# A change to a kernel

A Trainium2 kernel in raw Bass. Each change is traced through the code before it is run; then its result is given, and at the end why.

## The inputs

From the reference program:

~~~python
D_MODEL = 1024
BATCH = 1
SEQ = 256
DEPTH = 2
DEC_BATCH = 8
DEC_SEQ = 8
PAST_LEN = 2048
PAGE_SIZE = 128
A_HEADS = 8
A_HEAD = 64
A_WIDTH = A_HEADS * A_HEAD
LORA_W = 64
LORA_A = 64
LORA_G = 160
SHIFT_W = 3 * A_WIDTH + LORA_W + LORA_A + LORA_G
A_SPLITS = [A_WIDTH, 2 * A_WIDTH, 3 * A_WIDTH, 3 * A_WIDTH + LORA_W, 3 * A_WIDTH + LORA_W + LORA_A]
GN_EPS_A = 64e-5
B_HEADS = 8
B_DK = 64
B_DV = 128
B_QK = B_HEADS * B_DK
B_V = B_HEADS * B_DV
RET_W = 2 * B_QK + 2 * B_V
RET_CHUNK = 128
ROPE_BASE = 10000.0
GN_EPS_B = 1e-5
IN_W = SHIFT_W + RET_W + 2 * D_MODEL
D_FF = -(-8 * D_MODEL // (3 * 256)) * 256
RMS_EPS = 1e-6
kernel_name = 'hybrid_rwkv7_retention_decoder'
_drawn_inputs = setup_inputs
def setup_inputs(seed: int = 0) -> dict:
    key = jax.random.key(seed)
    ks = jax.random.split(key, 32)
    f32 = jnp.float32
    nrm = lambda k, shape, s: jax.random.normal(k, shape, f32) * s
    gain = lambda k, shape: 1.0 + 0.05 * jax.random.normal(k, shape, f32)
    return {
        'x_prompt': nrm(ks[0], (BATCH, SEQ, D_MODEL), 1.0),
        'x_sample': nrm(ks[1], (DEC_BATCH, DEC_SEQ, D_MODEL), 1.0),
        'state_wkv': nrm(ks[2], (DEPTH, DEC_BATCH, A_HEADS, A_HEAD, A_HEAD), 0.1),
        'state_ret': nrm(ks[3], (DEPTH, DEC_BATCH, B_HEADS, B_DK, B_DV), 0.1),
        'state_shift': nrm(ks[4], (DEPTH, DEC_BATCH, SHIFT_W), 1.0),
        'norm_mix_pre': gain(ks[5], (DEPTH, D_MODEL)),
        'w_in': nrm(ks[6], (DEPTH, D_MODEL, IN_W), D_MODEL ** -0.5),
        'mu_shift': jax.random.uniform(ks[7], (DEPTH, SHIFT_W), f32),
        'w0': jax.random.uniform(ks[8], (DEPTH, A_WIDTH), f32, -6.0, 0.0),
        'lora_w_up': nrm(ks[9], (DEPTH, LORA_W, A_WIDTH), 0.5 * LORA_W ** -0.5),
        'a0': nrm(ks[10], (DEPTH, A_WIDTH), 0.3),
        'lora_a_up': nrm(ks[11], (DEPTH, LORA_A, A_WIDTH), 0.5 * LORA_A ** -0.5),
        'lora_g_up': nrm(ks[12], (DEPTH, LORA_G, A_WIDTH), LORA_G ** -0.5),
        'k_k': 0.85 + 0.02 * jax.random.normal(ks[13], (DEPTH, A_WIDTH), f32),
        'k_a': gain(ks[14], (DEPTH, A_WIDTH)),
        'r_k': nrm(ks[15], (DEPTH, A_HEADS, A_HEAD), 0.1),
        'gn_a_gain': gain(ks[16], (DEPTH, A_WIDTH)),
        'gn_a_bias': nrm(ks[17], (DEPTH, A_WIDTH), 0.02),
        'w_out_a': nrm(ks[18], (DEPTH, A_WIDTH, D_MODEL), A_WIDTH ** -0.5),
        'gn_b_gain': gain(ks[19], (DEPTH, B_V)),
        'gn_b_bias': nrm(ks[20], (DEPTH, B_V), 0.02),
        'w_out_b': nrm(ks[21], (DEPTH, B_V, D_MODEL), B_V ** -0.5),
        'w_o': nrm(ks[22], (DEPTH, D_MODEL, D_MODEL), D_MODEL ** -0.5),
        'norm_mix_post': gain(ks[23], (DEPTH, D_MODEL)),
        'norm_ffn_pre': gain(ks[24], (DEPTH, D_MODEL)),
        'w_ffn_gate': nrm(ks[25], (DEPTH, D_MODEL, D_FF), D_MODEL ** -0.5),
        'w_ffn_up': nrm(ks[26], (DEPTH, D_MODEL, D_FF), D_MODEL ** -0.5),
        'w_ffn_down': nrm(ks[27], (DEPTH, D_FF, D_MODEL), D_FF ** -0.5),
        'norm_ffn_post': gain(ks[28], (DEPTH, D_MODEL)),
    }
def setup_inputs(seed=0):
    import zlib
    import numpy as np
    out = dict(_drawn_inputs(seed))
    spreads = {}
    factors = {'gn_a_bias': 3.285, 'gn_b_bias': 2.971}
    for name, (base, spread) in spreads.items():
        noise = np.random.default_rng([zlib.crc32(name.encode()), seed]).standard_normal(out[name].shape)
        drawn = base * np.exp(spread * noise) if base else spread * noise
        out[name] = __import__('jax').numpy.asarray(drawn.astype(out[name].dtype))
    for name, factor in factors.items():
        out[name] = (out[name] * factor).astype(out[name].dtype)
    return out
~~~

## The kernel

This version passes the check below. Parts that the changes do not touch are left out, as marked.

~~~python
import numpy as np
import concourse.bass as bass
from concourse import mybir
from concourse.alu_op_type import AluOpType as ALU
from contextlib import ExitStack
DEPTH, D, KT = 2, 1024, 8
TP, NSEQ, SEQ_S = 256, 8, 8
TS = NSEQ * SEQ_S
T = TP + TS
HP, C = 4, 64
NST = HP + 1
NCHUNK = TP // C
# ... lines 13 to 19 left out
T_WOA, T_WOB, T_WO, T_GU, T_DOWN, NT = 55, 59, 67, 75, 119, 141
G_WOA, G_WOB, G_WO, G_GU, G_DOWN, NG = 55, 63, 71, 79, 123, 131
RING, EARLY, OPEN = 3, 6, 5
# ... lines 23 to 40 left out
M_X1T, M_X1, M_STRT, M_STR, M_INC, M_LT, M_LOW, M_RST = 0, 64, 128, 256, 384, 512, 576, 832
NMK = M_RST + T
R_D, R_DS, R_DQ, R_DK, R_KE, R_QX, NRC = 0, 2048, 2304, 2816, 2832, 2864, 2928
GAMMA8 = [float((1.0 - 2.0 ** (-5.0 - h)) ** 8) for h in range(8)]
LORA = (0, 4, 1, 5, 2, 6, 3, 7, 8, 9, 10, 11)
ZPLAN = [("za", j) for j in range(6)] + [("act", 0)] + [("za", j) for j in (6, 7)] + [("lora", i) for i in range(4)] + [("za", 8)] \
    + [("lora", i) for i in range(4, 8)] + [("za", 9), ("kk", 0)] + [("lora", i) for i in range(8, 12)] \
# ... lines 48 to 75 stand in the diff
V_AT, A_AT, P_AT = ({op: i + 1 for i, op in enumerate(ops)} for ops in (V_OPS, A_OPS, P_OPS))
SEQ = [("w", 0), ("u", 0), ("ys", 0), ("w", 1), ("u", 1), ("as0", SAMPLE), ("ys", 1), ("w", 2), ("as1", SAMPLE), ("u", 2),
       ("as2", SAMPLE), ("ys", 2), ("as3", SAMPLE), ("w", 3), ("w", SAMPLE), ("u", 3), ("u", SAMPLE), ("ys", 3), ("y", SAMPLE),
       ("s0", SAMPLE), ("s1", SAMPLE), ("s2", SAMPLE), ("s3", SAMPLE)]
V_FIRST = max(j for j, _ in PIECE_AT.values()) + 1
FILL_AFTER = {("w", 0): [("turn", 0)], ("u", 0): [("turn", 1)], ("ys", 0): [("tile", 4)], ("w", 1): [("turn", 2)],
              ("u", 1): [("turn", 3)], ("ys", 1): [("tile", 5)], ("w", 2): [("turn", 4)], ("ys", 2): [("tile", 6)],
              ("as3", SAMPLE): [("turn", 5)], ("w", 3): [("tile", 7)], ("w", SAMPLE): [("turn", 6)], ("u", 3): [("turn", 7)]}
# ... lines 84 to 90 left out
TAIL_USES = [n for n in TAIL if n[0] not in ("s", "gate")]
# ... lines 92 to 109 left out
def program(nc, x_t, wts, pvec, lora, shift0, fixed, rmask, trig, rconst, wkv_st, ret_d, ret_t,
# ... lines 111 to 115 left out
    with ctx:
# ... lines 117 to 121 left out
        def at(name, kb, cols, dt=F32):
            assert kb * KB + cols * 4 <= 126 * KB
            return nc.alloc_sbuf_tensor_at(name, [128, cols], dt, offset=int(arena_base + kb * KB))
# ... lines 125 to 139 left out
        sig, cs, p_in, p_prev, p_inv, a_gate, kk, tmp4 = (at(n, 5 * i, 4 * T) for i, n in enumerate(
            ("sig", "cs", "p_in", "p_prev", "p_inv", "a_gate", "kk", "tmp4")))
        xt, makt, e_sq, m_sq = (at(n, 5 * i, 1280) for i, n in enumerate(("xt", "makt", "e_sq", "m_sq")))
        x_sq, v_st = at("x_sq", 113.75, 1280), at("v_st", 119, 1280)
# ... lines 144 to 158 stand in the diff
        asr = at("asr", 36, 512)
        p_sq = [at("p_sq0", 40, 1280), at("p_sq1", 45, 1280)]
# ... lines 161 to 167 stand in the diff
        cos_sin = at("cos_sin", 113.75, 2 * T)
        rot_tmp = at("rot_tmp", 116.25, T)
        v_tok = at("v_tok", 38, 2560)
        retp = [at("retp", 36, 384), at("retp_last", 123.5, 128)]
# ... lines 172 to 192 left out
        core = [ctx.enter_context(nc.psum_tensor(f"core{i}", [128, 512], F32)) for i in range(5)]
# ... lines 194 to 196 left out
        def bank(g):
# ... lines 198 to 208 left out
        def many(n, *names, unit=1):
            return [Signal(name, n, unit) for name in names]
# ... lines 211 to 243 left out
        ret_upd_evac, = many(2 * HP, "ret_upd_evac")
        state_begun, = many(1, "state_begun")
        lora_done, lora_evac = many(12, "lora_done", "lora_evac")
        kk_sum, kk_max, bonus_sum, mean_a, cent_a, squared_a, var_a, log_a = many(
# ... lines 248 to 254 stand in the diff
        round_p, = many(len(P_OPS), "round_p")
        old_decayed, = many(HP, "old_decayed")
        aside_done, aside_evac = many(len(ASIDE), "aside_done", "aside_evac")
        seq_done, = many(len(SEQ), "seq_done")
# ... lines 259 to 297 left out
        def c4(t):
            return t[:, 0:4 * T].rearrange("p (c t) -> p c t", c=4)
        def ch(t, c, lo=0, hi=T):
            return t[:, c * T + lo:c * T + hi]
        def stream(t, s):
            if s < HP:
                return t[:, s * T:s * T + TP].rearrange("p (m t) -> p m t", m=4)
            return c4(t)[:, :, TP:T]
        def pairs(t, s, w):
            return t[:, s * 4 * w:(s + 1) * 4 * w].rearrange("p (m c) -> p m c", m=4)
        def step_mats(t, c, w):
# ... lines 309 to 314 stand in the diff
            return t.rearrange("p m (a c) -> p m a c", a=2)[:, :, i, :]
        def gate_of(j):
            return ch((s_gate, s_ga, s_gb)[(j - T_GATE) // 8], (j - T_GATE) % 8)
# ... lines 318 to 323 left out
        def bc(ap, axis, n):
            shape = list(ap.shape)
            return ap.unsqueeze(axis).broadcast_to(shape[:axis] + [n] + shape[axis:])
        ident, blk, pick, ones = (fx[:, o:o + 128] for o in (F_ID, F_BLK, F_PICK, F_ONES))
        i2 = fx[:, F_I2:F_I2 + C]
# ... lines 329 to 335 left out
        def kind(s, o):
            return o + C * (s == HP)
        def made(layer, op):
            if op in V_AT:
                return round_v(layer, V_AT[op])
            return round_a(layer, A_AT[op])
        def emptied(layer, job):
            name, lv, s = job
# ... lines 344 to 347 left out
        def round_bank(job):
            return banks[(JOB_AT[job] - 1) % ROUND_BANKS]
        block = ctx.enter_context(nc.Block())
        @block.sync
        def _(sp):
# ... lines 353 to 361 left out
            def swaps(layer):
                sp.wait_ge(*round_v(layer, len(V_OPS)))
                sp.wait_ge(*round_p(layer, len(P_OPS)))
                sp.dma_start(cos_sin[:, :], trig).then_inc(trig_loaded.sem, 16)
                for i in range(4):
                    to, of = 32 * i, 32 * (i ^ 1)
                    sp.dma_start(qk_rot[to:to + 32, :], qk_raw[of:of + 32, :]).then_inc(qk_swapped.sem, 16)
# ... lines 369 to 377 left out
        def _(pool):
            def plus_one(t, s):
                return pool.tensor_tensor(pairs(t, s, C), pairs(t, s, C), bc(i2, 1, 4), ALU.add)
            def by_seq(t):
                return t.rearrange("p m (s t) -> p m s t", s=NSEQ)
            pool.memset(h_hi[:, 8 * T:].bitcast(F32), 0.0).then_inc(pad_ready, 1)
# ... lines 384 to 389 stand in the diff
                        pool.wait_ge(*made(layer, op))
                        plus_one(xt, s).then_inc(round_p.sem, 1)
                    elif name == "x":
# ... lines 393 to 399 stand in the diff
                    elif name == "p":
                        pool.wait_ge(*made(layer, ("m", 0, s)))
                        if lv >= 3:
                            pool.wait_ge(*round_done(layer, JOB_AT["e", lv - 2, s]))
                        pool.tensor_tensor(pairs(p_sq[lv % 2], s, C), pairs(m_sq, s, C), mask(M_LOW + C * (lv - 1)), ALU.mult)\
                            .then_inc(round_p.sem, 1)
# ... lines 406 to 413 stand in the diff
                    steps[0] += 1
                    ins.then_inc(pool_step.sem, 1)
                def rotate(i):
                    if i in (0, HP):
                        both = cos_sin[:, :].rearrange("p (a t) -> p a t", a=2)
                        link(pool.tensor_tensor(both, both, bc(root[:, :], 1, 2), ALU.mult))
# ... lines 420 to 423 left out
                    pool.tensor_tensor(ch(qk_rot, i), ch(qk_rot, i), rot_tmp[:, :], ALU.add).then_inc(rotated.sem, 1)
# ... lines 425 to 430 left out
                pool.wait_ge(*seq_done(layer, SEQ_AT["as3", SAMPLE]))
                for h in range(HP):
                    s3 = s0_st[:, h * 512:(h + 1) * 512].rearrange("p (s c) -> p s c", s=NSEQ)
                    pool.tensor_tensor(s3, s3, bc(seq_decay[:, h * NSEQ:(h + 1) * NSEQ], 2, C), ALU.mult).then_inc(old_decayed.sem, 1)
                for i in range(6, 8):
                    rotate(i)
                for i in range(HP):
                    pool.wait_ge(*squared_a(layer, i + 1))
                    pool.tensor_tensor(ch(y_a, i), ch(y_a, i), ch(g_a, i), ALU.mult).then_inc(y_gated.sem, 1)
                for hp in range(HP):
                    pool.wait_ge(*v_summed(layer, hp + 1))
                    if hp == 0:
                        pool.wait_ge(*seq_done(layer, SEQ_AT["s3", SAMPLE]))
# ... lines 444 to 448 left out
                    pool.tensor_tensor(v_cent[hp % 2][:, 512:640].rearrange("p (a d) -> p a d", a=1),
                                       v_sample(hp).rearrange("p (a d) -> p a d", a=1), bc(sums[:, 4:5], 2, 128), ALU.add).then_inc(v_centred.sem, 1)
                assert steps[0] == POOL_STEPS, steps
        @block.scalar
        def _(act):
            act.dma_start(pv[:, :].rearrange("p (d n) -> p d n", d=DEPTH), pvec.rearrange("d p n -> p d n")).then_inc(vec_loaded, 16)
            act.dma_start(fx[:, :], fixed).then_inc(fixed_loaded, 16)
            def load_consts(layer):
                act.dma_start(lora_w[:, :], lora[layer]).then_inc(lora_loaded.sem, 16)
                act.dma_start(shift_in[:, :], shift0[layer]).then_inc(shift_loaded.sem, 16)
                act.dma_start(mk[:, :], rmask).then_inc(mask_loaded.sem, 16)
# ... lines 460 to 465 left out
            made = [0]
            def high_all(upto):
                while made[0] <= min(upto, DEPTH * NT - 1):
# ... lines 469 to 472 left out
                    act.activation(w_hi[n % RING][:, :], w_raw[n % RING][:, :], ACT.Copy).then_inc(hi_ready.sem, 1)
                    made[0] += 1
            def open_x(layer, k, gain, ready):
                for c in range(KT):
                    ready(c)
                    act.activation(ch(h_hi, c), ch(x, c), ACT.Copy, scale=vec_of(layer)(gain, c)).then_inc(h_high.sem, 1)
# ... lines 479 to 489 left out
            for layer in range(DEPTH):
# ... lines 491 to 505 left out
                def x_root(k):
                    act.wait_ge(*x_partial(layer, k))
                    act.activation(acc[:, :], core[0][:, 0:T], ACT.Copy).then_inc(x_parted.sem, 1)
# ... lines 509 to 522 left out
                def lora_out(n):
                    i = LORA[n]
                    act.wait_ge(*lora_done(layer, n + 1))
                    ps = core[n % 5][:, 0:T]
# ... lines 527 to 532 left out
                    ins.then_inc(lora_evac.sem, 1)
                def keys(_):
                    act.wait_ge(*zs_ready(layer, 7))
                    for i in range(HP):
                        act.activation(ch(kk, i), ch(zs, 3 + i), ACT.Copy, scale=vec("k_k", i)).then_inc(kk_made.sem, 1)
                    act.wait_ge(*kk_made(layer, HP))
                    act.activation(tmp4[:, :], kk[:, :], ACT.Square).then_inc(kk_sq.sem, 1)
# ... lines 540 to 542 left out
                def qk(j):
                    act.wait_ge(*finished(layer, j))
                    high(j + RING)
                    act.activation(ch(qk_raw, j - T_QK), bank(j)[:, 0:T], ACT.Copy).then_inc(dense_evac_a.sem, 1)
# ... lines 547 to 559 left out
                act.wait_ge(*b_ready(layer, 1))
                act.dma_start(s0_st[:, :], wkv_st[layer]).then_inc(s0st_loaded.sem, 16)
                def values(j):
# ... lines 563 to 567 left out
                    act.activation(v_f[(j - T_V) % len(v_f)][:, :], bank(j)[:, 0:T], ACT.Copy).then_inc(v_feat.sem, 1)
                for i, slot in enumerate(ROUNDS, 1):
                    for job in map(named, slot.split()):
                        if not on_act(job):
                            continue
                        name, lv, s = job
# ... lines 574 to 581 stand in the diff
                        act.activation(to, round_bank(job)[:, 0:256].rearrange("p (m c) -> p m c", m=4), ACT.Copy).then_inc(round_a.sem, 1)
                    if i in PIECE_AT and PIECE_AT[i][1][1] == KT:
                        values(T_V + PIECE_AT[i][0])
                def turned_values(h):
                    act.wait_ge(*v_turned(layer, h + 1))
                    vt = v_tok[:, 0:2048].rearrange("p (b c) -> p b c", b=2)
                    act.activation(vt[:, :, h * 128:(h + 1) * 128], core[4][:, 0:256].rearrange("p (b c) -> p b c", b=2), ACT.Copy)
                    own = slice(C * (h % 2), C * (h % 2) + C)
                    act.activation(v_sample(h // 2)[own], core[4][own, 256:384], ACT.Copy).then_inc(v_tok_ready.sem, 1)
                def aside(name, c):
                    act.wait_ge(*aside_done(layer, ASIDE_AT[name, c]))
                    b, o = seq_place(name, c)
                    ps = banks[b][:, o:o + 256].rearrange("p (m c) -> p m c", m=4)
# ... lines 595 to 602 left out
                    act.activation(to, ps, ACT.Copy).then_inc(aside_evac.sem, 1)
# ... lines 604 to 617 left out
                act.wait_ge(*seq_evac(layer, EVAC_AT["u", SAMPLE]))
# ... lines 619 to 621 left out
                act.dma_start(wkv_p[layer], s_st[:, :]).then_inc(wkvp_stored.sem, 16)
                act.wait_ge(*seq_evac(layer, EVAC_AT["y", SAMPLE]))
# ... lines 624 to 632 left out
                for what, i in TAIL:
# ... lines 634 to 638 left out
                    elif what == "mean":
                        act.wait_ge(*cent_a(layer, i + 1))
                        act.activation(ch(sq_a, i), ch(y_a, i), ACT.Square).then_inc(squared_a.sem, 1)
# ... lines 642 to 649 left out
                act.activation(sq_a[:, :], sq_a[:, :], ACT.Exp, scale=-0.5).then_inc(root_a.sem, 1)
                act.wait_ge(*seq_evac(layer, EVAC_AT["s3", SAMPLE]))
# ... lines 652 to 694 left out
                for i in range(8):
                    if i % 2 == 0:
                        act.wait_ge(*yb_done(layer, i // 2 + 1))
                    act.activation(ch(h_hi, i), o_of(i), ACT.Copy).then_inc(yb_high.sem, 1)
                    high(T_WOA + 2 + i // 2)
                high(T_WO + 2 - 1)
                def project_out(before, after, group0, gain, k):
                    for c in range(8):
# ... lines 703 to 705 left out
                        act.activation(ch(sq8_mixed if k == 1 else sq8, c), bank(g)[:, 0:T], ACT.Square).then_inc(y_squared.sem, 1)
                        act.activation(ch(y_out, c), bank(g)[:, 0:T], ACT.Copy, scale=vec(gain, c)).then_inc(dense_evac_a.sem, 1)
# ... lines 708 to 742 left out
        def _(dve):
# ... lines 744 to 760 left out
            for layer in range(DEPTH):
                vec = vec_of(layer)
                steps = [0]
                def link(ins):
                    steps[0] += 1
                    ins.then_inc(dve_step.sem, 1)
                    dve.wait_ge(*dve_step(layer, steps[0]))
# ... lines 768 to 776 left out
                def norm_add(k, added, lows, after=None):
# ... lines 778 to 793 left out
                    for i, (lo, hi) in enumerate(X_GROUPS):
# ... lines 795 to 797 left out
                        dve.tensor_tensor(xs, xs, y, ALU.add).then_inc(added.sem, 1)
# ... lines 799 to 815 left out
                def shifted(j):
# ... lines 817 to 819 left out
                    dve.tensor_tensor(z[:, 1 + TP:ZW].rearrange("p (s t) -> p s t", s=NSEQ)[:, :, 1:],
                        *(t[:, TP:T].rearrange("p (s t) -> p s t", s=NSEQ) for t in (bank(j), root)), ALU.mult).then_inc(dense_evac_v.sem, 1)
# ... lines 822 to 828 left out
                    dve.scalar_tensor_tensor(ch(zs, j, TP, T).rearrange("p (s t) -> p s t", s=NSEQ), seqs(diff), vec("mu", j), seqs(z),
                        ALU.mult, ALU.add).then_inc(zs_ready.sem, 1)
# ... lines 831 to 836 left out
                dve.wait_ge(*lora_evac(layer, 8))
# ... lines 838 to 851 left out
                zk, zr, zv = (zs[:, o * T:(o + 4) * T] for o in (3, 7, 11))
                dve.wait_ge(*kk_sq(layer, 1))
                dve.wait_ge(*lora_evac(layer, 8))
# ... lines 855 to 858 left out
                for i in range(HP):
                    dve.scalar_tensor_tensor(ch(bonus, i), ch(zr, i), vec("r_k", i), ch(zk, i), ALU.mult, ALU.mult).then_inc(bonus_in.sem, 1)
                    dve.wait_ge(*bonus_in(layer, i + 1))
                dve.wait_ge(*exp_ready(layer, 1))
                pi4, pp4, pn4 = c4(p_in), c4(p_prev), c4(p_inv)
                link(dve.tensor_copy(chunk_decay[:, :].rearrange("p (h m) -> p h m", h=HP), pi4[:, :, C - 1:TP:C]))
                link(dve.tensor_copy(seq_decay[:, :].rearrange("p (h s) -> p h s", h=HP), pi4[:, :, TP + SEQ_S - 1:T:SEQ_S]))
                def both(out_of, a, b, last=True):
                    for lo, hi, s0, s1 in ((0, TP, 0, HP), (TP, T, HP, NST)):
                        u, v = (t[:, :, lo:hi].rearrange("p h (m c) -> p h m c", c=C) for t in (a, b))
                        ins = dve.tensor_tensor(out_of(s0, s1), u, v, ALU.mult)
# ... lines 870 to 884 stand in the diff
                for i in range(HP):
                    dve.wait_ge(*bonus_sum(layer, i + 1))
                    dve.tensor_tensor(ch(bonus, i), core[i][:, 0:T], ch(zv, i), ALU.mult).then_inc(bonus_out.sem, 1)
# ... lines 888 to 897 stand in the diff
                        low(layer, T_V + LOW_AT[i])
                    if on_act(job):
                        continue
                    name, lv, s = job
# ... lines 902 to 913 stand in the diff
                            masked(m_sq, p64, kind(s, M_STR))
                    elif name == "e":
                        masked(e_sq, p64, M_LT)
                    else:
                        t = pairs(xt if name == "dt" else x_sq, s, C)
                        dve.tensor_tensor(t, t, p64, ALU.subtract).then_inc(round_v.sem, 1)
                dve.wait_ge(*round_v(layer, len(V_OPS)))
# ... lines 921 to 934 left out
                def after_step(step):
# ... lines 936 to 938 left out
                    if name == "w":
                        if c == 0:
                            dve.tensor_copy(h4(w), pv64("w'", c)).then_inc(seq_evac.sem, 1)
                        else:
                            dve.wait_ge(*aside_evac(layer, ASIDE_AT["w'", c]))
                            dve.tensor_tensor(h4(w), pv64("w", c), h4(w_vs if c == SAMPLE else w_v), ALU.add).then_inc(seq_evac.sem, 1)
                    elif name == "u":
                        dve.tensor_scalar(h4(u), pv64("u", c), -1.0, None, ALU.mult).then_inc(seq_evac.sem, 1)
                        if c == SAMPLE:
                            dve.wait_ge(*seq_evac(layer, EVAC_AT["u", SAMPLE]))
                    elif name == "ys":
# ... lines 950 to 955 left out
                        else:
                            link(dve.tensor_tensor(h4(s_st), pv64("s", c), h4(s_v), ALU.add))
                        dve.tensor_tensor(h4(s_st), h4(s_st), decay, ALU.mult).then_inc(seq_evac.sem, 1)
                        y = c4(y_a)[:, :, c * C:(c + 1) * C]
                        dve.tensor_tensor(y, y, pv64("y", c), ALU.add).then_inc(seq_evac.sem, 1)
                    elif name == "as3":
                        dve.tensor_copy(asr[:, :], core[2][:, :]).then_inc(seq_evac.sem, 1)
                        for h in range(2):
                            spread(h, v_exp, pairs(v_st, HP, C)[:, h, :])
# ... lines 965 to 971 stand in the diff
                        st = s0_st[:, h * 512:(h + 1) * 512]
                        dve.wait_ge(*old_decayed(layer, h + 1))
                        for q in range(2):
                            part = st[:, 256 * q:256 * q + 256]
                            link(dve.tensor_tensor(part, part, of_v[q][:, 0:256], ALU.add))
                            ins = dve.tensor_tensor(part, part, of_u[q][:, 0:256], ALU.add)
# ... lines 978 to 981 left out
                def gate_bonus(i):
                    dve.scalar_tensor_tensor(ch(bonus, i), ch(bonus, i), vec("gna_b", i), ch(g_a, i), ALU.add, ALU.mult).then_inc(bonus_gated.sem, 1)
# ... lines 984 to 989 left out
                def gate(j):
                    dve.wait_ge(*finished(layer, j))
                    dve.tensor_tensor(gate_of(j), bank(j)[:, 0:T], root[:, :], ALU.mult).then_inc(dense_evac_v.sem, 1)
                def make_qexp(hp):
                    dve.wait_ge(*rotated(layer, hp + 1))
                    q4 = bc(ch(qk_rot, hp, TP, T).rearrange("p (j t) -> p j t", j=4), 2, 4)
                    m4 = bc(rc_small[:, R_QX - R_DQ:NRC - R_DQ].rearrange("p (a t) -> p a t", a=4), 1, 4)
                    dve.tensor_tensor(q_exp[:, :].rearrange("p (j a t) -> p j a t", j=4, a=4), q4, m4, ALU.mult).then_inc(qexp_ready.sem, 1)
                    dve.wait_ge(*qexp_ready(layer, hp + 1))
                for what, i in TAIL_V:
# ... lines 1000 to 1005 left out
                    elif what == "mean":
                        ps = core[TAIL_USES.index((what, i)) % 2][:, 0:T]
                        dve.wait_ge(*mean_a(layer, i + 1))
                        dve.scalar_tensor_tensor(ch(y_a, i), ps, -1.0 / C, ch(y_a, i), ALU.mult, ALU.add).then_inc(cent_a.sem, 1)
# ... lines 1010 to 1028 left out
                def finish_ya(i):
# ... lines 1030 to 1036 left out
                    split(ch(ya_hi, i), ch(ya_lo, i), ch(y_a, i)).then_inc(ya_ready.sem, 1)
# ... lines 1038 to 1116 left out
                for g in range(G_WOA, G_WOB):
                    dve.wait_ge(*finished(layer, g))
                    t = ch(s_ga, g - G_WOA)
                    dve.tensor_tensor(t, bank(g)[:, 0:T], t, ALU.mult).then_inc(dense_evac_v.sem, 1)
# ... lines 1121 to 1132 left out
                for c in range(8):
                    g = G_WOB + c
                    dve.wait_ge(*finished(layer, g))
                    dve.tensor_tensor(tmp1[:, :], bank(g)[:, 0:T], ch(s_gb, c), ALU.mult).then_inc(dense_evac_v.sem, 1)
# ... lines 1137 to 1147 left out
                for q in range(FK // 2):
                    g = G_GU + 4 * q
                    for i, t in ((0, silu_g[0]), (2, silu_g[1]), (1, up_g[0]), (3, up_g[1])):
                        dve.wait_ge(*finished(layer, g + i))
                        dve.tensor_tensor(t[:, :], bank(g + i)[:, 0:T], root[:, :], ALU.mult).then_inc(dense_evac_v.sem, 1)
# ... lines 1153 to 1163 left out
                made = [T_DOWN + EARLY]
# ... lines 1165 to 1172 left out
        def _(pe):
            pe.wait_ge(fixed_loaded, 16)
            pe.wait_ge(pad_ready, 2)
            for layer in range(DEPTH):
                def mm(out, lhsT, rhs, start=True, stop=True):
                    return pe.matmul(out, lhsT, rhs, start=start, stop=stop)
                def open_bank(g):
# ... lines 1180 to 1185 left out
                    elif g == T_GATE + 6:
                        pe.wait_ge(*seq_evac(layer, EVAC_AT["s3", SAMPLE]))
# ... lines 1188 to 1218 left out
                def x_sum(k, half):
                    pe.wait_ge(*x_squared(layer, (k - 1) * KT + 4 * half + 4))
# ... lines 1221 to 1228 left out
                def opening(j0, g0, high, ready, first, order):
                    for k, i, *rest in order:
# ... lines 1231 to 1237 left out
                        whole, lo, both = bank(g)[:, 0:T], rest == ["low"], rest == []
# ... lines 1239 to 1254 left out
                def lora_mm(n):
# ... lines 1256 to 1259 left out
                    if n >= 5:
                        pe.wait_ge(*lora_evac(layer, n - 4))
                    ps, c = core[n % 5][:, 0:T], (i % 4) * 128
# ... lines 1263 to 1274 left out
                for what, i in ZPLAN:
# ... lines 1276 to 1280 left out
                    elif what == "sum":
                        pe.wait_ge(*kk_sq(layer, 1))
                        pe.wait_ge(*lora_evac(layer, 12))
# ... lines 1284 to 1293 left out
                def halves(out, lhsT, rhs, start=True, stop=True):
                    mm(out[0:C], lhsT[0:C], rhs[0:C], start, stop)
                    return mm(out[C:2 * C], lhsT[C:2 * C], rhs[C:2 * C], start, stop)
                def across(out, lhsT, rhs, start=True, stop=True):
                    mm(out[C:2 * C], lhsT[0:C], rhs[0:C], start, stop)
                    return mm(out[0:C], lhsT[C:2 * C], rhs[C:2 * C], start, stop)
                waited = {}
                def need(signal):
                    sem, value = signal
                    if waited.get(sem.name, -1) < value:
                        pe.wait_ge(sem, value)
                        waited[sem.name] = value
                def operands(job):
                    name, lv, s = job
                    if name == "e":
                        need(masked_by_pool(layer, "p", lv, s) if lv else made(layer, ("m", 0, s)))
                        need(made(layer, ("dt", lv - 1, s)) if lv else masked_by_pool(layer, "xt", 0, s))
                    elif name in ("dt", "d"):
                        need(made(layer, ("e", lv, s)))
                        need(made(layer, ("d", lv - 1, s)) if lv else masked_by_pool(layer, "x", 0, s))
                    elif name in ("tk", "tb") and s == HP:
# ... lines 1315 to 1320 stand in the diff
                    b128 = slice((4 * s + m) * 128, (4 * s + m + 1) * 128)
                    b64 = slice((4 * s + m) * C, (4 * s + m + 1) * C)
                    of = slice(m * C, (m + 1) * C)
                    ps, ps64 = bank[:, m * 128:(m + 1) * 128], bank[:, of]
# ... lines 1325 to 1340 stand in the diff
                        return turned(ps64, x_sq[:, b64], e_sq[:, b64])
                    return halves(ps64, e_sq[:, b64], x_sq[:, b64])
                pe.wait_ge(*bonus_out(layer, HP))
                for i, slot in enumerate(ROUNDS, 1):
                    pair = [named(t) for t in slot.split()]
                    for job in pair:
                        n = JOB_AT[job] - 1
                        if n >= ROUND_BANKS:
                            need(emptied(layer, JOBS[n - ROUND_BANKS]))
                        elif n == len(core):
                            pe.wait_ge(*evacuated_by(layer, T_V - 1))
# ... lines 1352 to 1359 stand in the diff
                def turn(h):
                    pe.wait_ge(*v_feat(layer, h + 1))
                    if h:
# ... lines 1363 to 1384 left out
                for name, c in SEQ:
                    w, u = (wu_s, wu_s) if c == SAMPLE else (w_st, u_st)
                    def mat(t, h, w):
                        return step_mats(t, c, w)[:, h, :]
                    def out(what, h):
                        b, o = seq_place(what, c)
                        return banks[b][:, o + h * C:o + (h + 1) * C]
                    def col(t, h):
                        return t[:, h * C:(h + 1) * C]
                    def beside(h):
                        for what, cc in BESIDE.get((name, c), []):
                            b, o = seq_place(what, cc)
                            ps = banks[b][:, o + h * C:o + (h + 1) * C]
# ... lines 1398 to 1401 left out
                            else:
                                ins = across(ps, step_mats(tok, cc, 128)[:, h, 0:C], step_mats(v_st, cc, C)[:, h, :])
# ... lines 1404 to 1407 left out
                        if first > 1:
                            pe.wait_ge(*aside_evac(layer, first - 1))
                    if name in ("as0", "as1", "as2", "as3"):
# ... lines 1411 to 1417 stand in the diff
                            if s % 2 == 0:
                                beside(s // 2)
                            ins = halves(o3[:, :, toks], col(s0_st, h * NSEQ + s), a3[:, :, toks])
                        done(ins)
                    elif name == "w":
                        if c == SAMPLE:
                            evac("as3", c)
                            pe.wait_ge(*aside_evac(layer, ASIDE_AT["y'", SAMPLE]))
                        elif c:
                            evac("ys", c - 1)
# ... lines 1428 to 1436 stand in the diff
                    elif name == "u":
                        evac("w", c)
                        for h in range(HP):
                            beside(h)
                            ins = halves(out("u", h), mat(xt, h, C), col(w, h))
                        done(ins)
                    elif name in ("ys", "y"):
                        evac("u", c)
# ... lines 1445 to 1451 stand in the diff
                            for h in range(HP):
                                ins = halves(out("s", h), mat(tok, h, 128)[:, C:2 * C], col(u, h))
                        done(ins)
# ... lines 1455 to 1459 left out
                def sample_state(h):
# ... lines 1461 to 1466 left out
                    tk = step_mats(tok, SAMPLE, 128)[:, h, :]
# ... lines 1468 to 1473 left out
                for what, i in TAIL:
# ... lines 1475 to 1484 left out
                    ps = core[use % 2][:, 0:T]
                    if what == "mean":
                        if i == 0:
                            evac("y", SAMPLE)
                        mm(ps, blk, ch(y_a, i)).then_inc(mean_a.sem, 1)
                    else:
                        pe.wait_ge(*squared_a(layer, i + 1))
                        mm(ps, blk, ch(sq_a, i)).then_inc(var_a.sem, 1)
# ... lines 1493 to 1519 left out
                for hp in range(HP):
# ... lines 1521 to 1538 left out
                    for u in range(2):
                        for j in range(4):
                            of = slice((2 * j + u) * 128, (2 * j + u + 1) * 128)
# ... lines 1542 to 1552 left out
                    for par in range(2):
                        ps, s2 = core[3 + par], st[:, par * 384:(par + 1) * 384]
                        mm(ps[:, 0:TP], vc[par], s2[:, 0:TP], True, False)
                        mm(ps[:, 128:TP], vc[2 + par], s2[:, TP:384], False, True)
                    both = core[3][:, TP:TP + 2 * TS]
                    mm(both, vc[4], sts[:, :], True, False)
                    mm(both, cross[:, :], rc_small[:, hp * 128:(hp + 1) * 128], False, True).then_inc(mixed.sem, 1)
# ... lines 1560 to 1615 left out
def constants():
# ... lines 1617 to 1641 left out
    for lv in range(1, 5):
# ... lines 1643 to 1662 left out
    j, of, tok = p // 32, p % 32 // 16, p // 32 * 16 + p % 16
# ... lines 1664 to 1673 left out
def layout(v):
# ... lines 1675 to 1701 left out
    last = lg[:, 128:].reshape(DEPTH, 32, 4, 128).transpose(0, 2, 1, 3).reshape(DEPTH, 128, 128)
# ... lines 1703 to 1739 left out
~~~

## The check

Each version is built for the chip and then run in the instruction-level simulator with its race detector on. The run must end, and the outputs must be finite and agree with the reference within bounds. A version can fail by a data race, a semaphore race, a deadlock, NaN or inf, wrong values, a read of memory that it has not written, or a refusal by the build. The simulator fills memory that was never written with NaN and refuses most reads of bytes that still belong to an earlier tile.

## Change 1, to the kernel above

~~~diff
--- before.py
+++ after.py
@@ -48,28 +48,27 @@
     + [("za", j) for j in range(10, 13)] + [("sum", 0)] + [("za", 13), ("za", 14)]
 SAMPLE = NCHUNK
 FLIP = (1, 2, 3)
-ROUNDS = ("vt0", "mt0 mx1", "mt1 mx2", "mt2 mx3", "mt3 kt0", "m0 kt1", "m1 kt2", "m2 kt3", "m3 e01", "mt4 e02", "e00 e03",
-          "m4 kt4", "tb0 dt01", "d01 tk0", "dt00 dt02", "d00 dt03", "d02 e11", "d03 tk1", "e10 e12", "e04 dt11", "dt10 e13",
-          "d10 dt12", "d11 tk2", "d12 dt13", "d13 e21", "e20 e22", "dt04 tk3", "d04 e23", "dt20 dt21", "d20 dt22", "d21 dt23",
-          "d22 tk4", "d23 e31", "e30 e32", "e14 vt1", "dt30 e33", "d30 dt31", "d31 dt32", "d32 dt33", "d33 vt2", "e40 e41",
-          "dt14 e42", "tb1 vt3", "dt40 e43", "tb2 dt41", "tb3 dt42", "tb4 vt4", "dt43")
+ROUNDS = ("vt0 vt4", "ma1 mx1", "mb1 mx2", "ma2 mx3", "mb2 ka0", "ma3 kb0", "mb3 ka1", "kb1 m1", "ka2 m2", "ma0 kb2", "mb0 ka3",
+          "kb3 m3", "m0 e01", "mt4 e02", "m4 e03", "e00 dt01", "d01 dt02", "d02 dt03", "dt00 e11", "d03 e12", "d00 e13", "e04 kt4",
+          "e10 dt11", "d11 dt12", "d12 dt13", "dt04 tk4", "dt10 e21", "d13 e22", "d10 e23", "d04 vt1", "e20 dt21", "d21 dt22", "d22 dt23",
+          "e14 vt2", "dt20 e31", "d23 e32", "d20 e33", "e30 dt31", "d31 dt32", "d32 dt33", "dt30 e41", "d33 e42", "d30 e43", "e40 dt41",
+          "dt14 dt42", "tb4 dt43", "dt40 vt3")
 THIRDS = ((0, 3), (3, 6), (6, 8))
-PIECE_AT = {at: (n // 3, THIRDS[n % 3]) for n, at in enumerate((2, 5, 8, 12, 16, 20, 24, 28, 32, 37, 42, 48))}
-LOW_AT = {10: 1, 18: 2, 30: 3, 42: 4}
+PIECE_AT = {at: (n // 3, THIRDS[n % 3]) for n, at in enumerate((4, 8, 12, 15, 19, 22, 26, 29, 33, 37, 40, 44))}
+LOW_AT = {12: 1, 20: 2, 31: 3, 42: 4}
 ROUND_BANKS = 6
-MASKS = ("xt0", "x1", "xt1", "x2", "xt2", "x3", "xt3", "x0", "p10", "p20", "p11", "p21", "p12", "p22", "p13", "p23", "xt4", "x4",
-         "p14", "k4", "b4", "kt0", "kt1", "p31", "p30", "p32", "p33", "kt2", "p41", "p40", "p42",
-         "p43", "kt3", "kt4")
+MASKS = ("x1", "xt1", "x2", "xt2", "x3", "xt3", "xt0", "p11", "p12", "x0", "p13", "xt4", "p10", "x4", "k4", "p21", "p22", "p23",
+         "p20", "p14", "b4", "kt0", "kt1", "p31", "p32", "p33", "p30", "kt2", "p41", "p42", "p43", "p40", "kt3", "kt4")
 def named(text):
     name = text.rstrip("0123456789")
     ns = [int(t) for t in text[len(name):]]
     return name, ns[0] if len(ns) == 2 else 0, ns[-1]
 def on_act(job):
     name, lv, s = job
-    return name in ("vt", "kt", "tk", "tb") or (name == "e" and lv > 0) or (name == "m" and s in FLIP)
+    return name in ("vt", "kt", "ka", "kb", "tk", "tb") or (name == "e" and lv > 0) or (name == "m" and s in FLIP)
 JOBS = [named(t) for slot in ROUNDS for t in slot.split()]
 JOB_AT = {j: i + 1 for i, j in enumerate(JOBS)}
-PARTS = {"mt": ("xt", "mrb"), "m": ("x", "m"), "mx": ("x",)}
+PARTS = {"mt": ("xt", "mrb"), "ma": ("xt_a", "mrb_a", "tok_a"), "mb": ("xt", "mrb", "tok_b"), "m": ("x", "m"), "mx": ("x",)}
 V_OPS = [(part, lv, s) for name, lv, s in JOBS if not on_act((name, lv, s)) for part in PARTS.get(name, (name,))]
 A_OPS = [j for j in JOBS if on_act(j)]
 P_OPS = [named(t) for t in MASKS]
@@ -144,15 +143,15 @@
         zpad = at("zpad", 40, ZA * ZW)
         tok = at("tok", 50, 2560)
         lora_w = at("lora_w", 60, 1152)
-        ar = at("ar", 60, 2560)
-        b_st, k_st = at("b_st", 70, 1280), at("k_st", 75, 1280)
+        rai = at("rai", 60, 7680)
+        rb, a_st, k_st, eye = (rai[:, o:o + n] for o, n in ((0, 2560), (2560, 1280), (3840, 1280), (5120, C)))
         zs = at("zs", 80, ZA * T)
         mrb, mrk = at("mrb", 83.75, 1280), at("mrk", 88.75, 1280)
         diff = at("diff", 104, ZW)
         g_a, bonus = at("g_a", 99, 1280), at("bonus", 104, 1280)
         shift_in = at("shift_in", 125, ZA * NSEQ)
         mk = at("mk", 109, NMK)
-        w_st, u_st, s_st = at("w_st", 80, 256), at("u_st", 81, 256), at("s_st", 82, 256)
+        w_st, u_st, s_st = at("w_st", 80.25, 256), at("u_st", 81.25, 256), at("s_st", 82.25, 256)
         s0_st = at("s0_st", 24, 2048)
         v_f = [at("v_f0", 32, T), at("v_f1", 33.25, T), at("v_f2", 34.5, T), at("v_f3", 48, T)]
         wu_s = at("wu_s", 98, 256)
@@ -161,7 +160,7 @@
         k_dec, b_dec = at("k_dec", 36, 256), at("b_dec", 37, 256)
         w_v, s_v, w_vs = (at(n, kb, 256) for n, kb in (("w_v", 94), ("s_v", 95), ("w_vs", 96)))
         v_exp, u_exp = [at("v_exp0", 20, 256), at("v_exp1", 21, 256)], [at("u_exp0", 22, 256), at("u_exp1", 23, 256)]
-        y_a, sq_a = at("y_a", 70, 1280), at("sq_a", 75, 1280)
+        y_a, sq_a = at("y_a", 75, 1280), at("sq_a", 70, 1280)
         ret0 = [at("ret0_first", 0, 1024), at("ret0_rest", 20, 3072)]
         rc_small = at("rc_small", 4, NRC - R_DQ)
         qk_rot = at("qk_rot", 10, 8 * T)
@@ -248,7 +247,7 @@
             HP, "kk_sum", "kk_max", "bonus_sum", "mean_a", "cent_a", "squared_a", "var_a", "log_a")
         kk_root, root_a = many(1, "kk_root", "root_a")
         kk_made, bonus_gated, y_gated = many(HP, "kk_made", "bonus_gated", "y_gated")
-        k_ready, b_ready = many(1, "k_ready", "b_ready")
+        k_ready, b_ready, eye_ready = many(1, "k_ready", "b_ready", "eye_ready")
         round_done, = many(len(JOBS), "round_done")
         round_v, = many(len(V_OPS), "round_v")
         round_a, = many(len(A_OPS), "round_a")
@@ -309,6 +308,12 @@
             if c == SAMPLE:
                 return pairs(t, HP, w)
             return t[:, 0:HP * 4 * w].rearrange("p (s m c) -> p s m c", s=HP, m=4)[:, :, c, :]
+        def two(t, s, half, w):
+            return t[:, (4 * s + 2 * half) * w:(4 * s + 2 * half + 2) * w].rearrange("p (m c) -> p m c", m=2)
+        def row(s, m, n):
+            j = 4 * s + m
+            d = 2560 - C * j
+            return rai[:, 2 * C * j:2 * C * j + n * d].rearrange("p (x d) -> p x d", x=n)[:, :, 0:C]
         def h4(t, w=C):
             return t[:, 0:4 * w].rearrange("p (m c) -> p m c", m=4)
         def ar_of(t, i):
@@ -384,6 +389,8 @@
             pool.memset(h_lo[:, 8 * T:].bitcast(F32), 0.0).then_inc(pad_ready, 1)
             pool.wait_ge(fixed_loaded, 16)
             for layer in range(DEPTH):
+                pool.wait_ge(*lora_evac(layer, len(LORA)))
+                pool.tensor_copy(eye[:, :], i2).then_inc(eye_ready.sem, 1)
                 for op in P_OPS:
                     name, lv, s = op
                     if name == "xt":
@@ -393,7 +400,7 @@
                         pool.wait_ge(*made(layer, op))
                         plus_one(x_sq, s).then_inc(round_p.sem, 1)
                     elif name == "kt":
-                        pool.wait_ge(*made(layer, op))
+                        pool.wait_ge(*made(layer, op if s == HP else ("kb", 0, s)))
                         for t, o in ((makt, M_STRT), (mrk, M_INC)):
                             ins = pool.tensor_tensor(pairs(t, s, C), pairs(t, s, C), mask(kind(s, o)), ALU.mult)
                         ins.then_inc(round_p.sem, 1)
@@ -406,8 +413,8 @@
                     else:
                         if name == "k":
                             pool.wait_ge(*b_ready(layer, 1))
-                        t, dec = (k_st, k_dec) if name == "k" else (b_st, b_dec)
-                        pool.tensor_tensor(by_seq(h4(dec)), by_seq(pairs(t, s, C)),
+                        of, dec = (pairs(k_st, s, C), k_dec) if name == "k" else (ar_of(pairs(rb, s, 128), 1), b_dec)
+                        pool.tensor_tensor(by_seq(h4(dec)), by_seq(of),
                                            bc(seq_decay[:, :].rearrange("p (h s) -> p h s", h=HP), 3, SEQ_S), ALU.mult).then_inc(round_p.sem, 1)
                 steps = [0]
                 def link(ins):
@@ -574,8 +581,14 @@
                         act.wait_ge(*round_done(layer, JOB_AT[job]))
                         if name == "kt":
                             p128 = round_bank(job)[:, :].rearrange("p (m c) -> p m c", m=4)
-                            act.activation(pairs(makt, s, C), ar_of(p128, 0), ACT.Copy)
-                            act.activation(pairs(mrk, s, C), ar_of(p128, 1), ACT.Copy).then_inc(round_a.sem, 1)
+                            act.activation(pairs(mrk, s, C), ar_of(p128, 0), ACT.Copy)
+                            act.activation(pairs(makt, s, C), ar_of(p128, 1), ACT.Copy).then_inc(round_a.sem, 1)
+                            continue
+                        if name in ("ka", "kb"):
+                            p192, half = round_bank(job)[:, 0:384].rearrange("p (m x c) -> p m x c", m=2, x=3), name == "kb"
+                            act.activation(two(mrk, s, half, C), p192[:, :, 0, :], ACT.Copy)
+                            act.activation(two(makt, s, half, C), p192[:, :, 1, :], ACT.Copy)
+                            act.activation(two(tok, s, half, 128)[:, :, 0:C], p192[:, :, 2, :], ACT.Copy).then_inc(round_a.sem, 1)
                             continue
                         to = {"vt": pairs(v_st, s, C), "m": pairs(m_sq, s, C), "e": pairs(e_sq, s, C),
                               "tk": pairs(tok, s, 128)[:, :, 0:C], "tb": pairs(tok, s, 128)[:, :, C:2 * C]}[name]
@@ -870,15 +883,15 @@
                         if s0 == 0 or last:
                             link(ins)
                     return ins
-                def in_ar(i):
+                def in_rb(i):
                     def out(s0, s1):
-                        t = ar[:, s0 * 512:s1 * 512].rearrange("p (h m a c) -> p h m a c", a=2, c=C, m=4 if s0 == 0 else 1)
+                        t = rb[:, s0 * 512:s1 * 512].rearrange("p (h m a c) -> p h m a c", a=2, c=C, m=4 if s0 == 0 else 1)
                         return t[:, :, :, i, :]
                     return out
                 def in_st(t):
                     return lambda s0, s1: t[:, s0 * 256:s1 * 256].rearrange("p (h m c) -> p h m c", c=C, m=4 if s0 == 0 else 1)
                 low(layer, T_QK + 4)
-                both(in_ar(1), c4(zr), pi4)
+                both(in_rb(0), c4(zr), pi4)
                 low(layer, T_QK + 5)
                 both(in_st(k_st), c4(zk), pn4, last=False).then_inc(k_ready.sem, 1)
                 low(layer, T_QK + 6)
@@ -888,10 +901,10 @@
                 dve.wait_ge(*kk_root(layer, 1))
                 link(dve.scalar_tensor_tensor(kk[:, :], kk[:, :], KK_SCALE ** 0.5, tmp4[:, :], ALU.mult, ALU.mult))
                 low(layer, T_QK + 7)
-                both(in_ar(0), c4(kk), pp4)
+                both(in_st(a_st), c4(kk), pp4)
                 low(layer, T_V)
                 link(dve.tensor_tensor(a_gate[:, :], kk[:, :], a_gate[:, :], ALU.mult))
-                both(in_st(b_st), c4(a_gate), pn4, last=False).then_inc(b_ready.sem, 1)
+                both(in_rb(1), c4(a_gate), pn4, last=False).then_inc(b_ready.sem, 1)
                 dve.wait_ge(*b_ready(layer, 1))
                 for i, job in ((i, named(t)) for i, slot in enumerate(ROUNDS, 1) for t in slot.split()):
                     if i in LOW_AT and named(ROUNDS[i - 1].split()[0]) == job:
@@ -902,12 +915,17 @@
                     dve.wait_ge(*round_done(layer, JOB_AT[job]))
                     p128 = round_bank(job)[:, :].rearrange("p (m c) -> p m c", m=4)
                     p64 = round_bank(job)[:, 0:256].rearrange("p (m c) -> p m c", m=4)
-                    a_part, r_part = ar_of(p128, 0), ar_of(p128, 1)
+                    p192 = round_bank(job)[:, 0:384].rearrange("p (m x c) -> p m x c", m=2, x=3)
                     def masked(dst, src, m):
                         return dve.tensor_tensor(pairs(dst, s, C), src, mask(m), ALU.mult).then_inc(round_v.sem, 1)
                     if name == "mt":
-                        masked(xt, a_part, M_X1T)
-                        masked(mrb, r_part, kind(s, M_INC))
+                        masked(xt, ar_of(p128, 1), M_X1T)
+                        masked(mrb, ar_of(p128, 0), kind(s, M_INC))
+                    elif name in ("ma", "mb"):
+                        half = name == "mb"
+                        for t, x_, o in ((xt, 1, M_X1T), (mrb, 0, M_INC)):
+                            dve.tensor_tensor(two(t, s, half, C), p192[:, :, x_, :], bc(mk[:, o:o + C], 1, 2), ALU.mult).then_inc(round_v.sem, 1)
+                        dve.tensor_copy(two(tok, s, half, 128)[:, :, C:2 * C], p192[:, :, 2, :]).then_inc(round_v.sem, 1)
                     elif name in ("m", "mx"):
                         masked(x_sq, p64, M_X1)
                         if name == "m":
@@ -965,7 +983,7 @@
                     elif name == "y":
                         y = c4(y_a)[:, :, TP:T]
                         dve.wait_ge(*aside_evac(layer, ASIDE_AT["y'", c]))
-                        link(dve.tensor_tensor(y, y, ar_of(h4(asr, 128), 1), ALU.add))
+                        link(dve.tensor_tensor(y, y, ar_of(h4(asr, 128), 0), ALU.add))
                         dve.tensor_tensor(y, y, pv64("y", c), ALU.add).then_inc(seq_evac.sem, 1)
                     elif name in ("s0", "s1", "s2", "s3"):
                         h = int(name[1])
@@ -1315,6 +1333,8 @@
                         need(masked_by_pool(layer, "k" if name == "tk" else "b", 0, s))
                     elif name != "vt":
                         need(b_ready(layer, 1))
+                        if name in ("ma", "mb", "ka", "kb"):
+                            need(eye_ready(layer, 1))
                 def product(job, m):
                     name, lv, s = job
                     bank = round_bank(job)
@@ -1325,16 +1345,19 @@
                     turned = across if s in FLIP else halves
                     if name == "vt":
                         return across(ps64, stream(zs[:, 11 * T:15 * T], s)[:, m, :], i2)
-                    if name == "mt":
-                        return halves(ps, b_st[:, b64], ar[:, b128])
-                    if name == "kt":
-                        return across(ps, k_st[:, b64], ar[:, b128])
+                    b_of = rb[:, b128][:, C:2 * C]
+                    if name in ("ma", "mb", "ka", "kb"):
+                        ps192 = bank[:, m % 2 * 192:(m % 2 + 1) * 192].rearrange("p (x c) -> p x c", x=3)
+                        return halves(ps192, b_of, row(s, m, 3)) if name[0] == "m" else across(ps192, k_st[:, b64], row(s, m, 3))
+                    if name in ("mt", "kt"):
+                        ps128 = ps.rearrange("p (x c) -> p x c", x=2)
+                        return halves(ps128, b_of, row(s, m, 2)) if name == "mt" else across(ps128, k_st[:, b64], row(s, m, 2))
                     if name == "tk":
-                        return across(ps64, k_dec[:, of] if s == HP else k_st[:, b64], i2)
+                        return across(ps64, k_dec[:, of], i2)
                     if name == "tb":
-                        return halves(ps64, b_dec[:, of] if s == HP else b_st[:, b64], i2)
+                        return halves(ps64, b_dec[:, of], i2)
                     if name in ("m", "mx"):
-                        return (across if name == "mx" else halves)(ps64, ar[:, b128][:, 0:C], b_st[:, b64])
+                        return (across if name == "mx" else halves)(ps64, a_st[:, b64], b_of)
                     if name == "e":
                         return turned(ps64, (p_sq[lv % 2] if lv else m_sq)[:, b64], xt[:, b64])
                     if name == "dt":
@@ -1352,8 +1375,11 @@
                         operands(job)
                     for m in range(4):
                         for job in pair:
-                            ins = product(job, m)
-                            if m == 3:
+                            half = job[0] in ("ma", "mb", "ka", "kb")
+                            if half and m >= 2:
+                                continue
+                            ins = product(job, m + 2 * (job[0] in ("mb", "kb")))
+                            if m == (1 if half else 3):
                                 ins.then_inc(round_done.sem, 1)
                     if i in PIECE_AT:
                         piece(T_V + PIECE_AT[i][0], *PIECE_AT[i][1])
@@ -1411,7 +1437,7 @@
                         h = int(name[2])
                         if h == 0:
                             pe.wait_ge(*s0st_loaded(layer, 1))
-                        a3 = mat(ar, h, 128).rearrange("p (a t) -> p a t", a=2)
+                        a3 = row(SAMPLE, h, 2)
                         o3 = core[2][:, h * 128:(h + 1) * 128].rearrange("p (a t) -> p a t", a=2)
                         for s in range(NSEQ):
                             toks = slice(s * SEQ_S, (s + 1) * SEQ_S)
@@ -1428,9 +1454,9 @@
                         for h in range(HP):
                             beside(h)
                             if c == SAMPLE:
-                                ins = halves(out("w", h), asr[:, h * 128:h * 128 + C], i2)
+                                ins = halves(out("w", h), asr[:, h * 128 + C:h * 128 + 2 * C], i2)
                             elif c:
-                                ins = halves(out("w", h), mat(ar, h, 128)[:, 0:C], col(s_st, h))
+                                ins = halves(out("w", h), mat(a_st, h, C), col(s_st, h))
                             else:
                                 ins = across(out("w'", h), mat(makt, h, C), mat(v_st, h, C))
                         done(ins)
@@ -1445,7 +1471,7 @@
                         for h in range(HP):
                             state = c not in (0, SAMPLE)
                             if state:
-                                halves(out("y", h), col(s_st, h), mat(ar, h, 128)[:, C:2 * C], True, False)
+                                halves(out("y", h), col(s_st, h), mat(rb, h, 128)[:, 0:C], True, False)
                             beside(h)
                             ins = halves(out("y", h), col(u, h), mat(mrb, h, C), not state, True)
                         if name == "ys":
~~~

### Trace

**Step 1. Hunks in order.**
- Schedule: `ROUNDS` has 47 slots, with jobs `ma`, `mb`, `ka`, `kb` for s 0 to 3; `PIECE_AT`, `LOW_AT`, `MASKS`, `on_act` and `PARTS` follow.
- Memory: `rai` at 60 KB holds `rb`, `a_st`, `k_st`, `eye`; `w_st`, `u_st`, `s_st` move by 0.25 KB; `y_a` and `sq_a` swap.
- `eye_ready` is new; helpers `two` and `row` are new.
- Pool: a copy into `eye`, a new `kt` wait, a new source for `b_dec`.
- ACT: `kt` parts exchanged; `ka`/`kb` evacuate three parts.
- DVE: `in_rb`, `a_st`, exchanged `mt` parts, `ma`/`mb`, index 0 of `asr`.
- PE: the `eye_ready` need, new products, the half-job loop, and operands of `as`, `w` and `ys`.

**Step 2. Does `row` name the right columns?** With j = 4s + m, d = 2560 − 64j, and the slice starts at 128j. x = 0 gives column 128j, which is r of `rb`. x = 1 gives 2560 + 64j, which is `a_st` block j. x = 2 gives 5120, which is `eye`. At j = 0 the addresses are 0, 2560, 5120; at j = 7 they are 896, 3008, 5120; at j = 16 with n = 2 they are 2048 and 3584. The end is 128j + 3d = 7680 − 64j at most, inside `rai`. The partition step is untouched, so the operand is legal.

**Step 3. What lies under `rai`?** Bytes used reach column 5184: 60 KB + 20.25 KB = 80.25 KB. `rb` is 60–70, `a_st` 70–75, `k_st` 75–80, `eye` 80–80.25. The declared rest, up to 90 KB, is never addressed. `eye` falls on the first 64 columns of `zs` chunk 0, a lora input (k starts at chunk 3). Could Pool overwrite it under a lora matmul? `pool.wait_ge(*lora_evac(layer, len(LORA)))` comes first, and each evacuation follows its matmul. `i2` is covered by `fixed_loaded`. PE reads `eye` only after `need(eye_ready(layer, 1))`, and `waited` is reset per layer. `w_st` 80.25, `u_st` 81.25 and `s_st` 82.25 to 83.25 clear both `eye` and `mrb` at 83.75.

**Step 4. Are the products the same mathematics?** The old `mt` gave a first and r second; now r is 0 and a is 1. DVE uses `ar_of(p128, 1)` for `xt` and 0 for `mrb`, while ACT uses 0 for `mrk` and 1 for `makt`. In `ma`, the third column block is b.T times identity, formerly `tb`; it goes to `tok` columns C to 2C. In `ka`, the `across` form puts k.T in columns 0 to C, formerly `tk`. Both match. `m` takes `a_st` as stationary and `b_of = rb[:, b128][:, C:2 * C]`, written by `both(in_rb(1), ...)`. `as` produces r then a in `asr`; `y` adds index 0 and `w` reads `h * 128 + C` onward, both consistent. `w` for c uses `mat(a_st, h, C)` and `ys` uses columns 0 to C of `rb`, which is r. `b_dec` takes index 1, which is b.

**Step 5. PSUM shape.** Two blocks of 192 fp32 columns are 1536 bytes, inside a 2 KiB bank. Each product is a single group on its own columns, so clearing the written bits by one start loses nothing, by the Trainium skill's PSUM page: bits, not data, are cleared. `p192` views 384 columns as 2 × 3 × 64, as written.

**Step 6. Does `round_done` count in job order?** A half job increments at m = 1, a full job at m = 3. A full job listed first with a half job second would let the second increment answer the first job's wait. Mixed slots are `ma1 mx1`, `mb1 mx2`, `ma2 mx3`, `kb1 m1`, `ka2 m2`, `kb3 m3`: the half job is first in each. Slots of two halves, such as `mb2 ka0`, increment in list order. For `mb`, m 0 and 1 become 2 and 3, at bank offsets 0 and 192. The counts hold.

**Step 7. Counts of `round_v` and `round_a`.** `PARTS` gives `ma` and `mb` three parts each; the DVE loop increments for `xt`, `mrb`, then `tok`, in that order. `("xt", 0, s)` belongs to `mb`, so Pool's `plus_one` follows both halves. `ka` and `kb` each increment once on ACT; Pool waits `("kb", 0, s)`, which follows `ka` on the same in-order queue. The body of `emptied` is left out; it must resolve the last part of `ma`, and no printed line settles that.

**Step 8. Can the in-order queues lock?** `MASKS` has 18 + 16 = 34 names, the old set. First trips: `x1` needs slot 2, `xt1` slot 3, `xt0` slot 11, `x0` slot 13, `xt4` slot 14, `x4` slot 15. PE's first needs are `e01` in slot 13 (`xt1`, m1), `e00` in slot 16 (`xt0`, m0) and `d00` in slot 21 (`x0`). Middle: `p31` waits `e11` in slot 19 and serves `e31` in slot 35; `p14` precedes and serves `e14` in slot 34. Last: `p40` waits `e20` in slot 31 and serves `e40` in slot 44; `kt4` waits slot 22. No wait points forward.

**Step 9. In-place buffers.** `e` of level lv + 1 overwrites `e_sq` and needs `d` of lv issued earlier: `e13` in 21 follows `d03` in 20, `e20` in 31 follows `d10` in 29, `e40` in 44 follows `d30` in 43. `dt` reads `x_sq` before `d` changes it: `dt01`/`d01` are 16/17, `dt23`/`d23` are 33/36, `dt30`/`d30` are 41/43. `dt42` in 45 needs `e42` in 42, and `dt43` in 46 needs `e43` in 43. All hold.

**Step 10. Pieces and rings.** Last thirds stand at slots 12, 22, 33, 44. Lows at 12, 20, 31 precede first thirds at 15, 26, 37. `v_f3` at 48–49.25 KB overlaps `p_sq1`; it is filled after slot 44, while `e33` is in 37 and `e14` in 34, and matmuls complete in order. Bank five is first used at n = 5 (`mx2`), still under the `evacuated_by` wait.

**Step 11. Early and moved tenants.** `tok` is now written in slot 2; `zpad` below it is read by DVE before `b_ready`, which PE waits for. `y_a` at 75 lies over `k_st`, whose last readers are the rounds and `k4`, before the first `ys`. `a_st` at 70 is still read by `w` 3, while `sq_a` is written only after `cent_a`: the swap is needed and sufficient. Later tenants of 70–80, of 50–60 or of 123–124 (early `vt4`) may be in lines left out. The first wait before `w` 0 on `vt3`, now last, is left out too.

**Step 12. Weighing.** No printed line yields a fault. The riskiest new access is PE's read of `eye` over dead `zs`, closed by the `lora_evac` wait and `need(eye_ready(layer, 1))`. Remaining doubt lies in the unseen waits after the rounds, `emptied`, and hidden neighbours of moved buffers. The forecast is a pass.

Verdict before the run: it passes the check (chance of passing: 80 in 100).

### Result

The version passed the check. It also gave the right result on a Trainium2 chip.

## Why change 1 passed

A near version read memory that it had not written, or went out of bounds:

~~~text
RuntimeError: Attempt to read data for sbuf tensor rai_71 (id: 50) accessed memory that's potentially conflicting with
  - rb_67 (line 123, 
~~~

From that version to this one:

~~~diff
--- before.py
+++ after.py
@@ -49,6 +49,6 @@
 SAMPLE = NCHUNK
 FLIP = (1, 2, 3)
-ROUNDS = ("vt0 vt4", "ma1 mx1", "mb1 mx2", "ma2 mx3", "mb2 ka0", "ma3 kb0", "mb3 ka1", "m1 kb1", "m2 ka2", "ma0 kb2", "mb0 ka3",
-          "m3 kb3", "m0 e01", "mt4 e02", "m4 e03", "e00 dt01", "d01 dt02", "d02 dt03", "dt00 e11", "d03 e12", "d00 e13", "e04 kt4",
+ROUNDS = ("vt0 vt4", "ma1 mx1", "mb1 mx2", "ma2 mx3", "mb2 ka0", "ma3 kb0", "mb3 ka1", "kb1 m1", "ka2 m2", "ma0 kb2", "mb0 ka3",
+          "kb3 m3", "m0 e01", "mt4 e02", "m4 e03", "e00 dt01", "d01 dt02", "d02 dt03", "dt00 e11", "d03 e12", "d00 e13", "e04 kt4",
           "e10 dt11", "d11 dt12", "d12 dt13", "dt04 tk4", "dt10 e21", "d13 e22", "d10 e23", "d04 vt1", "e20 dt21", "d21 dt22", "d22 dt23",
           "e14 vt2", "dt20 e31", "d23 e32", "d20 e33", "e30 dt31", "d31 dt32", "d32 dt33", "dt30 e41", "d33 e42", "d30 e43", "e40 dt41",
@@ -144,8 +144,6 @@
         tok = at("tok", 50, 2560)
         lora_w = at("lora_w", 60, 1152)
-        rb = at("rb", 60, 2560)
-        a_st, k_st = at("a_st", 70, 1280), at("k_st", 75, 1280)
-        eye = at("eye", 80, C)
         rai = at("rai", 60, 7680)
+        rb, a_st, k_st, eye = (rai[:, o:o + n] for o, n in ((0, 2560), (2560, 1280), (3840, 1280), (5120, C)))
         zs = at("zs", 80, ZA * T)
         mrb, mrk = at("mrb", 83.75, 1280), at("mrk", 88.75, 1280)
~~~

The riskiest place is `row`: one matmul operand strides over r, a and the identity, at columns 128j, 2560 + 64j and 5120. All its reads go through `rai`, while DVE and Pool write through other names. The line that keeps it right is `rb, a_st, k_st, eye = (rai[:, o:o + n] for o, n in ((0, 2560), (2560, 1280), (3840, 1280), (5120, C)))`: writer and reader share one tensor.

The near version allocated `rb`, `a_st`, `k_st` and `eye` separately with `at(...)`, at the same 60, 70, 75 and 80 KB that these slices occupy, and `rai` over them. The message says a read of `rai_71` conflicts with `rb_67`; the reading instruction is not named, likely a matmul using `row`. The rule comes from the check statement and the message: most reads of bytes last written under another tensor are refused. Addresses are equal, so this refusal concerns ownership in the checker; the near version on a chip is not run.

The other hunk mends a second fault, not run. With `"m1 kb1"`, `kb1` increments `round_done` at m = 1 and `m1` at m = 3, so the wait for `m1` could be met early. Listing `kb1` first restores the order.

The trace in hindsight. The forecast was right. Steps 2 and 3 decide it by placing r, a and identity inside `rai`, but neither states that reads and writes must share one tensor, and the closing step names `eye` over `zs` as the riskiest access. Step 6 does close the increment order that the near version's `ROUNDS` lacked.

Step 8 is false in "PE's first needs are" with "`d00` in slot 21 (`x0`)": `dt00` in slot 19 needs `x0` first, by the branch `elif name in ("dt", "d")`. `x0` comes from slot 13, so its conclusion stands.

Steps 7, 11 and 12 left `emptied`, later tenants and the wait on `vt3` to left-out lines; the pass settles them for the simulator, and the correct chip result shows no harm there.

To carry over. When one operand is made to span several buffers, check that the bytes it reads were last written through slices of the allocation it reads through, since most reads of bytes last written under another tensor are refused, even at equal addresses. When jobs in a slot finish at different trips, check that their increments follow the order their waits count.
